# A change to a kernel

A Trainium2 kernel in raw Bass. Each change is traced through the code before it is run; then its result is given, and at the end why.

## The inputs

From the reference program:

~~~python
D_MODEL = 2048
BATCH = 1
SEQ = 256
DEPTH = 1
DEC_BATCH = 8
DEC_SEQ = 1
PAST_LEN = 1024
PAGE_SIZE = 128
M_HEADS = 4
M_DK = 256
M_DV = 256
M_CHUNK = 64
A_HEADS = 16
A_KV_HEADS = 4
A_HEAD_DIM = 64
A_GROUP = A_HEADS // A_KV_HEADS
WINDOW = 128
A_BLOCK = WINDOW
M_QK_W = M_HEADS * M_DK
M_V_W = M_HEADS * M_DV
A_Q_W = A_HEADS * A_HEAD_DIM
A_KV_W = A_KV_HEADS * A_HEAD_DIM
SPLIT_SIZES = (M_QK_W, M_QK_W, M_V_W, M_V_W, M_HEADS, M_HEADS, A_Q_W, A_KV_W, A_KV_W)
IN_COLS = 2 * M_QK_W + 2 * M_V_W + 2 * M_HEADS + A_Q_W + 2 * A_KV_W
MIX_WIDTH = M_V_W + A_Q_W
N_GROUPS = 4
EXPERTS_PER_GROUP = 8
N_EXPERTS = N_GROUPS * EXPERTS_PER_GROUP
TOP_K = 2
D_EXPERT = 512
MOE_BLOCK = 128
PLE_DIM = 256
EPS = 1e-6
kernel_name = 'hymba_mlstm_swa_hmoe_step'
_drawn_inputs = setup_inputs
def setup_inputs(seed: int = 0) -> dict:
    key = jax.random.key(seed)
    ks = jax.random.split(key, 32)
    f32 = jnp.float32
    def nrm(k, shape, scale):
        return jax.random.normal(k, shape, f32) * scale
    D = D_MODEL
    return {
        'x_prompt': nrm(ks[0], (BATCH, SEQ, D), 1.0),
        'x_sample': nrm(ks[1], (DEC_BATCH, DEC_SEQ, D), 1.0),
        'p_prompt': nrm(ks[2], (DEPTH, BATCH, SEQ, PLE_DIM), 1.0),
        'p_sample': nrm(ks[3], (DEPTH, DEC_BATCH, DEC_SEQ, PLE_DIM), 1.0),
        'state_mlstm_C': nrm(ks[4], (DEPTH, DEC_BATCH, M_HEADS, M_DV, M_DK), 0.1),
        'state_mlstm_n': nrm(ks[5], (DEPTH, DEC_BATCH, M_HEADS, M_DK), 0.5),
        'state_mlstm_m': nrm(ks[6], (DEPTH, DEC_BATCH, M_HEADS), 1.0),
        'state_swa_k': nrm(ks[7], (DEPTH, DEC_BATCH, WINDOW, A_KV_HEADS, A_HEAD_DIM), 1.0),
        'state_swa_v': nrm(ks[8], (DEPTH, DEC_BATCH, WINDOW, A_KV_HEADS, A_HEAD_DIM), 1.0),
        'g_mix': 1.0 + nrm(ks[9], (DEPTH, D), 0.05),
        'w_in': nrm(ks[10], (DEPTH, D, IN_COLS), D ** -0.5),
        'b_igate': nrm(ks[11], (DEPTH, M_HEADS), 0.1),
        'b_fgate': 3.0 + 3.0 * jax.random.uniform(ks[12], (DEPTH, M_HEADS), f32),
        'g_mh': 1.0 + nrm(ks[13], (DEPTH, M_V_W), 0.05),
        'attn_sinks': nrm(ks[14], (DEPTH, A_HEADS), 0.5),
        'w_out': nrm(ks[15], (DEPTH, MIX_WIDTH, D), MIX_WIDTH ** -0.5),
        'g_ffn': 1.0 + nrm(ks[16], (DEPTH, D), 0.05),
        'w_router_g': nrm(ks[17], (DEPTH, D, N_GROUPS), D ** -0.5),
        'b_router_g': nrm(ks[18], (DEPTH, N_GROUPS), 0.01),
        'w_router_e': nrm(ks[19], (DEPTH, D, N_EXPERTS), D ** -0.5),
        'b_router_e': nrm(ks[20], (DEPTH, N_EXPERTS), 0.01),
        'w_gate': nrm(ks[21], (DEPTH, N_EXPERTS, D, D_EXPERT), D ** -0.5),
        'w_up': nrm(ks[22], (DEPTH, N_EXPERTS, D, D_EXPERT), D ** -0.5),
        'w_down': nrm(ks[23], (DEPTH, N_EXPERTS, D_EXPERT, D), D_EXPERT ** -0.5),
        'g_ple': 1.0 + nrm(ks[24], (DEPTH, D), 0.05),
        'w_ple_gate': nrm(ks[25], (DEPTH, D, D), D ** -0.5),
        'w_ple_proj': nrm(ks[26], (DEPTH, PLE_DIM, D), PLE_DIM ** -0.5),
        'g_final': 1.0 + nrm(ks[27], (D,), 0.05),
    }
def setup_inputs(seed=0):
    import zlib
    import numpy as np
    out = dict(_drawn_inputs(seed))
    spreads = {}
    factors = {'attn_sinks': 4.213, 'b_router_g': 3.329, 'b_router_e': 3.255, 'g_ple': 6.6}
    for name, (base, spread) in spreads.items():
        noise = np.random.default_rng([zlib.crc32(name.encode()), seed]).standard_normal(out[name].shape)
        drawn = base * np.exp(spread * noise) if base else spread * noise
        out[name] = __import__('jax').numpy.asarray(drawn.astype(out[name].dtype))
    for name, factor in factors.items():
        out[name] = (out[name] * factor).astype(out[name].dtype)
    return out
~~~

## The kernel

This version passes the check below. Parts that the changes do not touch are left out, as marked.

~~~python
from collections import namedtuple
from contextlib import ExitStack
import numpy as np
import concourse.bass as bass
from concourse import mybir
F32 = mybir.dt.float32
F32R = mybir.dt.float32r
I32 = mybir.dt.int32
ALU = mybir.AluOpType
ACT = mybir.ActivationFunctionType
AX = mybir.AxisListType.X
P = 128
D = 2048
KD = D // P
SEQ, NS = 256, 8
NT = SEQ + NS
TILES = ((0, P), (P, P), (SEQ, NS))
MH, DK = 4, 256
AH, KV, HD = 16, 4, 64
WIN = 128
NG, NE, EPG = 4, 32, 8
# ... lines 22 to 27 left out
GW = 512
CK = 4
NCH = KD // CK
SLOTS = 32
# ... lines 32 to 35 left out
EK = 8
EI = 2
ECH = 3 * EI
# ... lines 39 to 56 left out
    def link(ins):
        engine.wait_ge(counted.sem, counted.inc(ins))
# ... lines 59 to 62 left out
        self.ps = ctx.enter_context(nc.psum_tensor("ps", [P, 8, 512], F32))
# ... lines 64 to 76 left out
    def sb(self, name, shape, dt=F32, ctx=None):
        return (ctx or self.ctx).enter_context(self.nc.sbuf_tensor(name, shape, dt))
# ... lines 79 to 81 left out
    g, c, _ = core.chunks[q]
    G = core.groups[g]
    if q >= NCH:
        used, _, last = core.chunks[q - NCH]
# ... lines 86 to 90 left out
    src = weight_group(G.weights, slice(G.col, G.col + GW))[:, k:k + CK, :]
    sp.dma_start(core.raw[:, q % NCH, :].rearrange("p (k c) -> p k c", k=CK), src).then_inc(core.raw_landed[q % NCH], 16)
def wait_copied(core, engine, g, j):
    own = core.groups[g].banks[j]
# ... lines 95 to 97 left out
    nc, ps = core.nc, core.ps
    g, c, last = core.chunks[q]
# ... lines 100 to 120 left out
def act_banks(core, act, g, dst, func=ACT.Copy):
# ... lines 122 to 129 left out
            core.nc.vector.tensor_copy(dst(j), core.ps[:, j, 0:NT]).then_inc(core.copied["V"], 1)
def mix_project(core, w, hT, mixT, pT, m, ctx):
    nc, ps = core.nc, core.ps
    S = lambda name, shape, dt=F32: core.sb(name, shape, dt, ctx)
    wg8 = core.wg8
    raw_h = mixT
    xT = pT[:, MV0:MV0 + KD, :]
# ... lines 137 to 154 left out
    core.first_spent = range(min(x.num for x in q.values()), max(x.num for x in q.values()) + 1)
    first, after = 0, core.first_chunk[A_GROUPS]
# ... lines 157 to 341 left out
                V.tensor_tensor(pT[:, GROUP_TILES[0] + j, :], ps[:, j, 0:NT], r_wide[:], ALU.mult).then_inc(core.copied["V"], 1)
# ... lines 343 to 391 left out
    nc, ps = core.nc, core.ps
    S = lambda name, shape, dt=F32: core.sb(name, shape, dt, ctx)
# ... lines 394 to 400 left out
    spread = S("spread", [AH, P])
# ... lines 402 to 406 left out
    first, after = core.first_chunk[A_GROUPS], core.first_chunk[A_GROUPS + X_GROUPS]
# ... lines 408 to 415 left out
    core.spent = range(min(x.num for x in q.values()), max(x.num for x in q.values()) + 1)
# ... lines 417 to 457 left out
            def project(n):
                project_chunk(core, pe, hT, first + n)
# ... lines 460 to 652 left out
    src = w["state_mlstm_C"][0, b].rearrange("h (v p) k -> p (h v) k", p=P)
    sp.dma_start(cst[:, b % C_SLOTS, :].rearrange("p (t k) -> p t k", k=DK), src).then_inc(core.state_landed[b % C_SLOTS], 16)
def mlstm(core, w, out, hT, pT, mixT, m, ctx):
    nc, ps = core.nc, core.ps
    S = lambda name, shape, dt=F32: core.sb(name, shape, dt, ctx)
# ... lines 658 to 672 left out
    junk = S("junk", [P, DK])
# ... lines 674 to 678 left out
    core.last_spent = range(min(x.num for x in q.values()), max(x.num for x in q.values()) + 1)
    first_group = A_GROUPS + X_GROUPS
    first, after = core.first_chunk[first_group], core.first_chunk[first_group + 2 + O_GROUPS]
# ... lines 682 to 684 left out
    with nc.Block() as block:
# ... lines 686 to 765 left out
            def project(n):
                project_chunk(core, pe, hT if first + n < gates_out else mixT, first + n)
# ... lines 768 to 868 left out
        def _(act):
# ... lines 870 to 921 left out
            nc.scalar.activation(vd[:, 0:4, :], ps[:, 4, 480:512].rearrange("p (h b) -> p h b", h=MH), ACT.Sqrt,
                                 scale=1.0 / DK, bias=core.eps[:]).then_inc(q["m_root"], 1)
            partial(3)
        @block.vector
        def _(dve):
# ... lines 927 to 1018 left out
            dve.sem_inc(q["m_hh"], 1)
# ... lines 1020 to 1042 left out
                o = num[:].rearrange("p (h v) b -> p v h b", v=2)[:, v]
                link(V.tensor_tensor(o, o, vd[:, 0:4, :], ALU.mult))
            link(V.tensor_tensor(num[:], num[:], core.gcols[:, 16:24].rearrange("p (j o) -> p j o", o=1).to_broadcast([P, 8, NS]),
                                 ALU.mult))
# ... lines 1047 to 1053 stand in the diff
    nc, ps = core.nc, core.ps
    pe.wait_ge(shared["hot_ready"], p + 1)
    for m in range(6):
        last = nc.tensor.matmul(ps[:, 4, 0:2 * NE], rt["hot"][:, m, :], rt["choice"][:, m].rearrange("p e c -> p (e c)"),
                                start=(m == 0), stop=(m == 5))
    last.then_inc(shared["table_done"], 1)
def one_hot(core, dve, rt, shared, rank):
    core.nc.vector.tensor_tensor(rt["hot"][:], rt["slot"][:].rearrange("p (o s) -> p o s", o=1).to_broadcast([P, 6, P]),
                                 rank.rearrange("p (m o) -> p m o", o=1).to_broadcast([P, 6, P]), ALU.is_equal
                                 ).then_inc(shared["hot_ready"], 1)
def slot_index(core, dve, rt, shared, p):
    V = core.nc.vector
    dve.wait_ge(shared["table_done"], p + 1)
    table = core.ps[:, 4, 0:2 * NE].rearrange("p (e c) -> p e c", c=2)
    V.tensor_scalar(rt["none"][:], table, 0.0, 4 * NONE, ALU.is_equal, ALU.mult).then_inc(shared["idx_step"], 1)
# ... lines 1069 to 1098 stand in the diff
    S = lambda name, shape, dt=F32: core.sb(name, shape, dt, ctx)
    tail = core.tail
    NL, WIDE = NG + NE, 64
    oT = S("oT", [P, KD, NT])
    wr = S("wr", [P, KD, WIDE])
    br = S("br", [P, NL])
    both_halves = S("logit_fold", [P, NL])
    lT = S("logits_T", [P, NT])
# ... lines 1107 to 1113 stand in the diff
    valid = S("valid", [P, 1])
    ids = S("ids", [P, 6, 2])
    spread = S("slot_spread", [SLOTS, P])
    ss, r = S("ffn_ss", [P, 3, 4]), S("ffn_r", [P, 3])
    junk, exp_first = S("ffn_junk", [P, GW]), S("exp_first", [P, 1])
# ... lines 1119 to 1127 stand in the diff
    def turned_rows(t):
        return part[:].rearrange("p k t -> p (k t)").rearrange("p (g c) -> p g c", g=4)[:, :, t * GW:(t + 1) * GW]
    def pool(pool):
        link = chain(pool, core.pool_chain)
        G = nc.gpsimd
        pool.sem_clear(core.last_spent)
        link(G.memset(wr[:], 0.0))
        pool.sem_inc(q["r_wr_clear"], 1)
        pool.wait_ge(q["r_xT"], 16)
        for k in range(8):
            G.tensor_tensor(part[:, k, :], part[:, k, :], oT[:, k, :], ALU.add).then_inc(q["r_added"], 1)
        pool.wait_ge(q["r_wr_landed"], 32)
        link(G.tensor_tensor(wr[:], wr[:], core.gcols[:, 24:40].rearrange("p (k o) -> p k o", o=1).to_broadcast([P, KD, WIDE]),
                             ALU.mult))
# ... lines 1142 to 1158 stand in the diff
        link(G.affine_select(out=valid[:], in_=valid[:], compare_op=ALU.is_gt, fill=0.0, base=NS, pattern=[[0, 1]],
                             channel_multiplier=-1))
        link(G.memset(lg[:, 2, :], 0.0))
        link(G.memset(core.pinT[:, :, SEQ:], 0.0))
        link(G.iota(rt["slot"][:].rearrange("p (a s) -> p a s", a=4), pattern=[[0, 4], [1, SLOTS]], base=0, channel_multiplier=0,
                    allow_small_or_imprecise_dtypes=True))
        for i in range(2):
# ... lines 1166 to 1168 left out
            link(G.tensor_scalar(ids[:, 3 * i + 2, :], ids[:, 3 * i + 2, :], valid[:], None, ALU.mult))
        link(G.iota(rt["level"][:], pattern=[[SLOTS, PASSES]], base=0, channel_multiplier=0, allow_small_or_imprecise_dtypes=True))
        link(G.memset(both_halves[:], 0.0))
        for h in range(2):
            own = slice(h * WIDE, h * WIDE + 32)
# ... lines 1174 to 1180 stand in the diff
            link(G.tensor_copy(rt["fold"][own, :], core.ident[own, own]))
            link(G.tensor_copy(spread[:, own], core.ident[0:SLOTS, 0:SLOTS]))
            link(G.memset(rt["quarter"][own, :], float(b - 4)))
            same = tail["same"][own, :].rearrange("p (b s) -> p b s", b=4)
# ... lines 1185 to 1195 stand in the diff
            sp.dma_start(dst, src).then_inc(core.expert_landed[at], 16)
        sp.dma_start(oT[:], core.xT_rows.rearrange("p (k t) -> p k t", k=KD)).then_inc(q["r_xT"], 16)
# ... lines 1198 to 1204 stand in the diff
        for t, (t0, n) in enumerate(TILES):
            src = w["p_prompt"][0, 0, t0:t0 + n, :] if t < 2 else w["p_sample"][0].rearrange("b s d -> (b s) d")
            sp.dma_start(pin[0:n, t, :], src).then_inc(q["r_pin"], 16)
# ... lines 1208 to 1216 left out
        sp.wait_ge(core.proj_done, 4 * (first_group + 4))
        sp.dma_start(core.wp, w["w_ple_proj"][0].rearrange("(k p) c -> p k c", p=P)).then_inc(q["r_wp"], 16)
        item(1)
# ... lines 1220 to 1228 stand in the diff
        def logits(g):
            if g == 0:
                pe.wait_ge(q["r_wr"], 1)
            for k in range(4 * g, 4 * g + 4):
                own = slice(k % 2 * WIDE, (k % 2 + 1) * WIDE)
                last = nc.tensor.matmul(ps[own, 7, 0:NT], wr[:, k, :], oT[:, k, :], start=(k < 2), stop=(k >= KD - 2))
            if g == 3:
                last.then_inc(q["r_logits"], 1)
        pe.sem_inc(shared["chunk_used"], ECH)
        pe.sem_inc(shared["x_turned"], 1)
        for g in range(4):
            project_chunk(core, pe, mixT, first + 2 * g)
            if g:
                turn(g - 1)
                logits(g - 1)
# ... lines 1244 to 1321 stand in the diff
        link(V.tensor_reduce(r[:], ss[:], AX, ALU.add))
        V.tensor_scalar(r[:], r[:], 1.0 / D, EPS, ALU.mult, ALU.add).then_inc(q["r_mean"], 1)
        dve.wait_ge(q["r_root"], 1)
        link(V.reciprocal(r[:], r[:]))
        V.tensor_copy(r[shifted, 2:3], r[0:NS, 2:3]).then_inc(q["r_scale"], 1)
        dve.wait_ge(q["r_folded"], 1)
        dve.wait_ge(q["r_br"], 32)
        dve.wait_ge(q["r_const"], 1)
        for t, (_, n) in enumerate(TILES):
            link(V.scalar_tensor_tensor(lg[0:n, t, :], ps[0:n, 0, t * NL:(t + 1) * NL], r[0:n, t:t + 1], br[0:n, :], ALU.mult, ALU.add))
        gl, le = lg[:, :, 0:NG], lg[:, :, NG:NL]
        def first_max(src, n, top, onehot, tmp, down):
            link(V.tensor_reduce(top, src, AX, ALU.max))
            link(V.tensor_tensor(tmp, src, wide(top, n), ALU.is_equal))
            link(V.tensor_tensor(tmp, tmp, over(down[:], n), ALU.mult))
            link(V.tensor_reduce(c[:, 9, :], tmp, AX, ALU.max))
            link(V.tensor_tensor(onehot, tmp, wide(c[:, 9, :], n), ALU.is_equal))
        first_max(gl, NG, c[:, 0, :], b4[:], a[:], down4)
        link(V.tensor_scalar(b4[:], b4[:], 1.0, BIG, ALU.subtract, ALU.mult))
# ... lines 1341 to 1362 stand in the diff
        dve.wait_ge(q["r_exp1"], 1)
        link(V.tensor_reduce(c[:, 1, :], a[:], AX, ALU.add))
        link(V.reciprocal(c[:, 2, :], c[:, 1, :]))
        dve.wait_ge(q["r_exp2"], 1)
        link(V.tensor_scalar(c[:, 6, :], c[:, 5, :], 1.0, None, ALU.add))
        link(V.reciprocal(c[:, 7, :], c[:, 6, :]))
        link(V.tensor_tensor(rt["wt"][:, 0, :], c[:, 7, :], c[:, 2, :], ALU.mult))
        link(V.tensor_tensor(rt["wt"][:, 1, :], rt["wt"][:, 0, :], c[:, 5, :], ALU.mult))
        dve.sem_inc(q["r_wt"], 1)
    return {"pool": pool, "sync": sync, "tensor": tensor, "scalar": scalar, "vector": vector}
def expert_chunk(core, w, m, i, e, at):
    rows = w[("w_gate", "w_up", "w_down")[m]][0]
    rows = rows.rearrange("e (i p k) c -> e i p (k c)", i=EI, p=P)
# ... lines 1376 to 1380 left out
def experts(core, w, rt, rows, ydram, routing, q, ctx):
    nc, ps = core.nc, core.ps
    S = lambda name, shape, dt=F32: core.sb(name, shape, dt, ctx)
    xe, xT, gu, yq, fold = rt["xe"], rt["xT"], rt["gu"], rt["yq"], rt["fold"]
    sig, hid = S("sig", [P, 4, SLOTS]), S("hid", [P, 4, SLOTS])
    moved = S("rank_moved", [P, 6])
    tail = core.tail
# ... lines 1388 to 1392 left out
    GATE, UP, XB, GB, YB = 0, 1, 2, 3, 4
# ... lines 1394 to 1404 left out
    with nc.Block() as block:
        @block.sync
        def _(sp):
            def load(e, n):
                for at in range(ECH):
                    sp.wait_ge(q["chunk_used"], n * ECH + (at + 1))
                    src, dst = expert_chunk(core, w, at // EI, at % EI, e, at)
                    sp.dma_start(dst, src).then_inc(landed[at], 16)
# ... lines 1413 to 1419 left out
            for a in range(4):
                src = core.x_res[0:NS, 2, :].rearrange("s (g a c) -> s a g c", g=4, a=4)
                sp.dma_start(tail["xs"][a * SLOTS:a * SLOTS + NS, :].rearrange("s (g c) -> s g c", g=4), src[:, a]
                             ).then_inc(tail["xs_landed"], 16)
            passes(sp, body)
# ... lines 1425 to 1453 stand in the diff
                    V.tensor_scalar(moved[:], rt["rank"][:], rt["level"][:, bass.ds(p, 1)], None, ALU.subtract
                                    ).then_inc(q["rank_moved"], 1)
# ... lines 1456 to 1461 stand in the diff
                    dve.wait_ge(q["sig_ready"], n + 1)
                    V.tensor_tensor(hid[:], ps[:, GB, 0:4 * SLOTS].rearrange("p (k s) -> p k s", k=4), sig[:], ALU.mult
                                    ).then_inc(q["h_step"], 1)
                    dve.wait_ge(q["h_step"], n + 1)
                    V.tensor_tensor(hid[:], ps[:, GB, 4 * SLOTS:8 * SLOTS].rearrange("p (k s) -> p k s", k=4), hid[:], ALU.mult
                                    ).then_inc(q["h_ready"], 1)
# ... lines 1468 to 1473 stand in the diff
        def _(pe):
            def x_turn(ix):
                pe.wait_ge(q["gathered"], ix * 16 + 16)
                pe.sem_inc(q["pe_tick"], 1)
                by_row = xe[:].rearrange("s (r k) -> s k r", k=EK)
                quarters = core.ident[:].rearrange("p (i h s) -> p h i s", i=EI, h=2)
                for k in range(EK):
                    for h in range(2):
                        last = nc.tensor.matmul(ps[h * 64:(h + 1) * 64, XB, k * 64:(k + 1) * 64], by_row[:, k, :],
                                                quarters[:, h], start=True, stop=True)
                last.then_inc(q["x_turned"], 1)
            def project(m, i, n):
                pe.wait_ge(landed[m * EI + i], n * 16 + 16)
                for k in range(EK):
                    own = slice(k % 4 * SLOTS, (k % 4 + 1) * SLOTS)
                    last = nc.tensor.matmul(ps[own, (GATE, UP)[m], :], xT[:, k, i * SLOTS:(i + 1) * SLOTS],
                                            chunk(m * EI + i)[:, k * GW:(k + 1) * GW], start=(i == 0 and k < 4),
                                            stop=(i == EI - 1 and k >= 4))
                last.then_inc(q["chunk_used"], 1)
            def folded(m, n):
                pe.wait_ge(q["gu_copied"], 2 * n + (m + 1))
                for j in range(4):
                    last = nc.tensor.matmul(ps[:, GB, (m * 4 + j) * SLOTS:(m * 4 + j + 1) * SLOTS],
                                            gu[:, m, :].rearrange("p (i r k) -> p i k r", i=EI, k=2)[:, j // 2, j % 2], fold[:], start=True, stop=True)
                last.then_inc(q[("gate_folded", "up_folded")[m]], 1)
            def down(n):
                pe.wait_ge(q["h_ready"], n + 1)
                for i in range(EI):
                    pe.wait_ge(landed[2 * EI + i], n * 16 + 16)
                    for k in range(2):
                        for a in range(4):
                            last = nc.tensor.matmul(ps[a * SLOTS:(a + 1) * SLOTS, YB, :], hid[:, 2 * i + k, :],
# ... lines 1506 to 1532 stand in the diff
                pool.wait_ge(sem, value)
                pool.sem_inc(q["pool_tick"], 1)
            def gather(column, ix):
                wait(q["x_turned"], ix + 1)
                nc.gpsimd.tensor_copy(gi[:], idx[:, column, 0]).then_inc(q["gather_idx"], 1)
                wait(q["gather_idx"], ix + 1)
                pool.indirect_dma_start(out=xe[:], out_offset=None, in_=rows4,
                                        in_offset=bass.IndirectOffsetOnAxis(ap=gi[:, 0:1], axis=0),
                                        bounds_check=4 * NT - 1, oob_is_err=False).then_inc(q["gathered"], 16)
            def scatter(column, iy):
# ... lines 1543 to 1545 left out
                pool.indirect_dma_start(out=y4, out_offset=bass.IndirectOffsetOnAxis(ap=si[:, 0:1], axis=0),
                                        in_=yq[:], in_offset=None,
                                        bounds_check=8 * NT - 1, oob_is_err=False).then_inc(q["y_stored"], 16)
            def body(p):
                wait(q["idx_ready"], p + 1)
                if isinstance(p, int):
                    pool.wait_ge(q["rows_stored"], 48)
                gather(slice(0, 1), p * (NE + 1))
                if isinstance(p, int):
# ... lines 1555 to 1557 left out
                    pool.sem_inc(q["xs_clear"], 1)
# ... lines 1559 to 1564 left out
                pool.sem_inc(q["pass_done"], 1)
            routing["pool"](pool)
            passes(pool, body)
def tail_stage(core, w, rt, ydram, out_p, out_s, ctx):
    nc, ps = core.nc, core.ps
    S = lambda name, shape, dt=F32: core.sb(name, shape, dt, ctx)
    tail = core.tail
    xs, yb, ybs, wts, pp, pps = (tail[n] for n in ("xs", "yb", "ybs", "wts", "pp", "pps"))
    gain_row = core.gain_row
    xT = core.more[:, 0:2, :].rearrange("p a (k t) -> p (a k) t", t=SEQ)
    xsT = S("gate_xsT", [P, KD, SLOTS])
    gate = S("gate", [P, 3, GW])
    junk = S("gate_junk", [P, GW])
    gain_s = S("gain_s", [P, GW])
    ss, roots = S("gate_ss", [P, 3, 4]), S("gate_roots", [P, 3])
# ... lines 1580 to 1592 left out
    with nc.Block() as block:
        @block.gpsimd
        def _(pool):
# ... lines 1596 to 1601 left out
        def _(sp):
            def rows(t, part):
# ... lines 1604 to 1630 left out
            gain = w["g_final"].rearrange("(o d) -> o d", o=1)
# ... lines 1632 to 1643 left out
            for a in range(4):
                dst = out_s.rearrange("b s (g a c) -> (b s) a g c", g=4, a=4)[:, a]
# ... lines 1646 to 1652 left out
        def _(pe):
# ... lines 1654 to 1725 left out
        def _(act):
            def take(m):
# ... lines 1728 to 1730 left out
                for k in range(4):
                    kk = 4 * part + k
                    ins = nc.scalar.activation(xT[:, kk, t * P:(t + 1) * P], ps[:, 6 + m % 2, k * P:(k + 1) * P], ACT.Copy,
                                               scale=core.gcols[:, 40 + kk:41 + kk])
                ins.then_inc(q["xT_copied"], 1)
            def square(m):
                kind, part = early[m]
                src = xs if kind == SMP else core.x_res[:, tile[kind], part * GW:(part + 1) * GW]
                if m:
                    act.wait_ge(q["t_squared"], m)
                else:
                    act.wait_ge(q["t_gain"], 1)
                act.wait_ge(q["x_added"], m + 1)
                nc.scalar.activation(junk[:], src, ACT.Square, accum_out=ss[:, kind, part:part + 1]).then_inc(q["t_squared"], 1)
# ... lines 1745 to 1757 left out
            for n, (g, kind) in enumerate(order):
# ... lines 1759 to 1763 left out
                if kind == SMP:
                    src, dst = ps[:, 4 + g % 2, 0:P], gate[:, kind, 0:P]
                else:
                    src, dst = ps[:, 2 * tile[kind] + g % 2, :], gate[:, kind, :]
# ... lines 1768 to 1782 left out
        def _(dve):
            link = chain(dve, core.dve_chain)
            V = nc.vector
            def add(m):
                kind, part = early[m]
                if kind == SMP:
                    dve.wait_ge(q["t_landed_s"], 128)
                    x, rows, weights = xs, ybs, [wts[:, i:i + 1] for i in range(2)]
                else:
                    t = tile[kind]
                    dve.wait_ge(q[f"t_landed{t}{part}"], 16)
                    own = slice(part * GW, (part + 1) * GW)
                    x, rows, weights = core.x_res[:, t, own], yb[:, t, :, own], [rt["wt"][:, i, t:t + 1] for i in range(2)]
# ... lines 1796 to 1805 left out
            bank = ps[:, 6, :].rearrange("p (k s) -> p k s", s=SLOTS)
# ... lines 1807 to 1817 left out
            for n, (g, kind) in enumerate(order):
                dve.wait_ge(q["gate_ready"], n + 1)
                if kind == SMP:
                    own = slice(g * P, (g + 1) * P)
                    o, p, x, gain, dst = gate[:, kind, 0:P], pps[:, own], xs[:, own], gain_s[:, own], ys[:, own]
                else:
                    t, own = tile[kind], slice(g * GW, (g + 1) * GW)
                    o, p, x, gain, dst = gate[:, kind, :], pp[:, t, own], core.x_res[:, t, own], gain_row[:, own], y[t][:, own]
# ... lines 1826 to 1830 left out
                V.tensor_tensor(dst, x, gain, ALU.mult).then_inc(q["y_weighted"], 1)
# ... lines 1832 to 1854 left out
def build(nc, w, out):
    with ExitStack() as ctx:
        core = Core(nc, ctx, projection_groups(w))
        core.raw = core.sb("raw", [P, RAW, 2048])
        core.x_res = core.sb("x_res", [P, 3, D])
        core.gain_row = core.sb("gain_row", [P, D])
        core.state_landed = [core.sem(f"state_landed{i}") for i in range(C_SLOTS)]
        rows = nc.dram_tensor("ffn_rows", (NT, D), F32, kind="Internal").ap()
        ydram = nc.dram_tensor("expert_rows", (2 * NT, D), F32, kind="Internal").ap()
        core.xT_rows = nc.dram_tensor("x_turned", (P, KD * NT), F32, kind="Internal").ap()
        core.amax_rows = nc.dram_tensor("amax_rows", (MH, SEQ), F32, kind="Internal").ap()
        core.kq_rows = nc.dram_tensor("kq_rows", (NS, 2 * MH * DK), F32, kind="Internal").ap()
        core.ident, core.ones = core.sb("ident", [P, P]), core.sb("ones", [P, P])
        core.upper, core.gcols = core.sb("upper", [P, P]), core.sb("gcols", [P, 56])
        core.eps, core.grows = core.sb("eps", [P, 1]), core.sb("grows", [56, P])
        core.more = core.sb("more", [P, RAW, 2048])
# ... lines 1871 to 1883 left out
                mlstm(core, w, out, hT, pT, mixT, m, s)
        core.expert_landed = [core.sem(f"expert_landed{i}") for i in range(ECH)]
        rt = {"slot": core.sb("slot", [P, P]), "level": core.sb("level", [P, PASSES]), "wt": core.sb("wt_tok", [P, 2, 3]),
# ... lines 1887 to 1893 stand in the diff
        rt["xT"] = flat[:, 1024:1536].rearrange("p (k s) -> p k s", k=EK)
        rt["yq"] = flat[:, 1536:2048]
        core.pinT = core.sb("pinT", [P, 2, SEQ + SLOTS])
        core.tail = {"xs": flat[:, 2048:2560], "ybs": flat[:, 2560:3584].rearrange("p (i c) -> p i c", i=2),
                     "pps": core.sb("pps", [P, GW]), "pp": core.wp,
                     "yb": core.more[:, 2:6, :].rearrange("p (t i) d -> p t i d", i=2),
                     "wts": core.sb("wts", [P, 2]), "same": core.sb("same", [P, P]), "xs_landed": core.sem("xs_landed")}
        with ExitStack() as s:
            shared = dispatch_sems(core)
# ... lines 1903 to 1927 left out
~~~

## The check

Each version is built for the chip and then run in the instruction-level simulator with its race detector on. The run must end, and the outputs must be finite and agree with the reference within bounds. A version can fail by a data race, a semaphore race, a deadlock, NaN or inf, wrong values, a read of memory that it has not written, or a refusal by the build. The simulator fills memory that was never written with NaN and refuses most reads of bytes that still belong to an earlier tile. The race detector takes semaphore waits and drains, with what follows from them, as order. Queue order serves between TensorE's matmuls and transposes, except in the row-tile case below; on another engine it does not order a compute instruction's write after an earlier compute instruction's read, whatever the distance. It also counts as data races, when nothing orders them, two engines on one PSUM bank and 32-partition quadrant, reads included; two matmuls from different row tiles of one tiling mode into one bank and quadrant; and two Pool instructions in which different Q7 cores both read or both write the same 16 partitions, the cores being counted from each operand's start partition. A wait on an engine's compute instruction covers its earlier compute instructions. Most reads of SBUF or PSUM bytes last written under another tensor's name are refused, padding included.

## Change 1, to the kernel above

~~~diff
--- before.py
+++ after.py
@@ -1047,7 +1047,7 @@
             link(V.tensor_tensor(mixT[:, 0:8, SEQ:NT], num[:], pT[:, MO0:MO0 + 8, SEQ:NT], ALU.mult))
 def dispatch_sems(core):
     names = ("chunk_used rank_moved hot_ready table_done idx_step idx_ready rows_stored flag_ready "
-             "gather_idx gathered x_turned x_copied gu_copied gate_folded up_folded sig_ready "
+             "gather_idx gathered x_turned x_copied gain_landed gu_copied gate_folded up_folded sig_ready "
              "h_step h_ready y_copied scatter_idx y_stored pass_done pool_tick pe_tick pp_ready pp_copied xs_clear").split()
     return {n: core.sem(n) for n in names}
 def slot_table(core, pe, rt, shared, p):
@@ -1069,30 +1069,34 @@
     V.tensor_scalar(rt["wide"][:], table, 4.0, rt["quarter"][:], ALU.mult, ALU.add).then_inc(shared["idx_step"], 1)
     dve.wait_ge(shared["idx_step"], p * 2 + 2)
     V.tensor_tensor(rt["idx"][:, 0:NE, :], rt["wide"][:], rt["none"][:], ALU.add).then_inc(shared["idx_ready"], 1)
+def ple_banks(g):
+    return (3, 1, 2) if g == 0 else (5, 6, 7)
 def ple_project(core, pe, shared, g):
     nc, ps = core.nc, core.ps
+    bank = ple_banks(g)
     for t in range(3):
         n = 3 * g + t
         if n >= 3:
             pe.wait_ge(shared["pp_copied"], n - 2)
         for k in range(2):
             if t < 2:
-                last = nc.tensor.matmul(ps[:, 5 + t, :], core.pinT[:, k, t * P:(t + 1) * P],
+                last = nc.tensor.matmul(ps[:, bank[t], :], core.pinT[:, k, t * P:(t + 1) * P],
                                         core.wp[:, k, g * GW:(g + 1) * GW], start=(k == 0), stop=(k == 1))
                 continue
             for a in range(4):
                 c = g * GW + a * P
-                last = nc.tensor.matmul(ps[a * SLOTS:(a + 1) * SLOTS, 7, 0:P], core.pinT[:, k, SEQ:],
+                last = nc.tensor.matmul(ps[a * SLOTS:(a + 1) * SLOTS, bank[2], 0:P], core.pinT[:, k, SEQ:],
                                         core.wp[:, k, c:c + P], start=(k == 0), stop=(k == 1))
         last.then_inc(shared["pp_ready"], 1)
 def ple_copy(core, act, shared, g):
     nc, ps, tail = core.nc, core.ps, core.tail
+    bank = ple_banks(g)
     act.wait_ge(shared["pp_ready"], 3 * g + 3)
     for t in range(3):
         if t < 2:
-            dst, src = core.wp[:, t, g * GW:(g + 1) * GW], ps[:, 5 + t, :]
+            dst, src = core.wp[:, t, g * GW:(g + 1) * GW], ps[:, bank[t], :]
         else:
-            dst, src = tail["pps"][:, g * P:(g + 1) * P], ps[:, 7, 0:P]
+            dst, src = tail["pps"][:, g * P:(g + 1) * P], ps[:, bank[2], 0:P]
         nc.scalar.activation(dst, src, ACT.Copy).then_inc(shared["pp_copied"], 1)
 def route(core, w, part, mixT, rt, rows, shared, ctx):
     nc, ps = core.nc, core.ps
@@ -1107,7 +1111,7 @@
     lg = S("lg", [P, 3, NL])
     a, b4 = S("ra", [P, 3, NG]), S("rb", [P, 3, NG])
     el, pick = S("el", [P, 3, NE]), S("pick", [P, 2, 3, NE])
-    both = S("both", [P, 3, NE])
+    both, before = S("both", [P, 4, NE]), S("before", [P, 3, NE])
     taken = rt["hot"][:].rearrange("p m s -> p (m s)")[:, 0:6 * NE].rearrange("p (m e) -> p m e", m=6)
     c = S("rc", [P, 10, 3])
     down4, down32 = S("down4", [P, NG]), S("down32", [P, NE])
@@ -1119,9 +1123,9 @@
     pin = S("pin", [P, 3, PLE])
     shifted = slice(32, 32 + NS)
     sample_rows = core.x_res[shifted, 2, :]
-    names = ("r_xT r_added r_ss r_gain r_wr_clear r_wr_landed r_wr r_br r_pin r_wp r_const r_squared r_turned r_taken r_logits "
-             "r_l_copied r_folded r_mean r_root r_scale r_gained r_scaled r_pin_turned r_pin_copied r_in1 r_in2 r_exp1 r_exp2 "
-             "r_rank r_ranked r_wt r_wts").split()
+    names = ("r_xT r_added r_ss r_wr_clear r_wr_landed r_wr r_br r_pin r_wp r_const r_squared r_turned r_taken r_taken1 r_logits "
+             "r_l_copied r_folded r_mean r_root r_scale r_scaled r_pin_turned r_pin_copied r_in1 r_in2 r_exp1 r_exp2 "
+             "r_rank r_before r_ranked r_wt r_wts").split()
     q = {n: core.sem(n) for n in names}
     first_group = A_GROUPS + X_GROUPS + 2 + O_GROUPS
     first = core.first_chunk[first_group]
@@ -1142,17 +1146,7 @@
         pool.sem_inc(q["r_wr"], 1)
         for k in range(8, KD):
             G.tensor_tensor(part[:, k, :], part[:, k, :], oT[:, k, :], ALU.add).then_inc(q["r_added"], 1)
-        pool.wait_ge(q["r_gain"], 16)
-        def gained(g):
-            for t, (_, n) in enumerate(TILES):
-                pool.wait_ge(q["r_taken"], 3 * g + t + 1)
-                own = slice(g * GW, (g + 1) * GW)
-                dst = turned_rows(t)[:, g, :] if t < 2 else sample_rows[:, own]
-                if t == 2:
-                    pool.wait_ge(q["r_gained"], 3 * g + 2)
-                G.tensor_tensor(dst, core.x_res[0:n, t, own], core.gain_row[0:n, own], ALU.mult).then_inc(q["r_gained"], 1)
-            pool.wait_ge(q["r_gained"], 3 * g + 3)
-        gained(0)
+        link(G.memset(both[:, 3, :], 0.0))
         link(G.iota(down4[:], pattern=[[-1, NG]], base=NG, channel_multiplier=0, allow_small_or_imprecise_dtypes=True))
         link(G.iota(down32[:], pattern=[[-1, NE]], base=NE, channel_multiplier=0, allow_small_or_imprecise_dtypes=True))
         link(G.memset(valid[:], 1.0))
@@ -1174,7 +1168,6 @@
             link(G.tensor_copy(both_halves[own, 0:32], core.ident[own, own]))
             own = slice(h * WIDE + 32, h * WIDE + 64)
             link(G.tensor_copy(both_halves[own, 32:NL], core.ident[own, own][:, 0:NL - 32]))
-        gained(1)
         link(G.memset(rt["xe"][:], 0.0))
         for b in range(4):
             own = slice(b * SLOTS, (b + 1) * SLOTS)
@@ -1185,11 +1178,6 @@
             link(G.tensor_copy(same, core.ident[own, own].rearrange("p (o s) -> p o s", o=1).to_broadcast([SLOTS, 4, SLOTS])))
         link(G.memset(rt["idx"][:, NE, :], int(4 * NONE)))
         pool.sem_inc(q["r_const"], 1)
-        gained(2)
-        gained(3)
-        pool.wait_ge(q["r_scale"], 1)
-        pool.wait_ge(q["r_gained"], 12)
-        G.tensor_scalar(sample_rows, sample_rows, r[shifted, 2:3], None, ALU.mult).then_inc(q["r_scaled"], 1)
     def sync(sp):
         def item(at):
             src, dst = expert_chunk(core, w, at // EI, at % EI, 0, at)
@@ -1198,7 +1186,7 @@
         sp.wait_ge(q["r_wr_clear"], 1)
         sp.dma_start(wr[:, :, 0:NG], w["w_router_g"][0].rearrange("(k p) c -> p k c", p=P)).then_inc(q["r_wr_landed"], 16)
         sp.dma_start(wr[:, :, NG:NL], w["w_router_e"][0].rearrange("(k p) c -> p k c", p=P)).then_inc(q["r_wr_landed"], 16)
-        sp.dma_start(core.gain_row[:], w["g_ffn"].to_broadcast([P, D])).then_inc(q["r_gain"], 16)
+        sp.dma_start(rt["gain"][:], w["g_ffn"][0].rearrange("(i p k) -> p i k", i=EI, p=P)).then_inc(shared["gain_landed"], 16)
         load_chunk(core, sp, first + NCH)
         sp.dma_start(br[:, 0:NG], w["b_router_g"].to_broadcast([P, NG])).then_inc(q["r_br"], 16)
         sp.dma_start(br[:, NG:NL], w["b_router_e"].to_broadcast([P, NE])).then_inc(q["r_br"], 16)
@@ -1220,9 +1208,10 @@
     def tensor(pe):
         def turn(g):
             wait_copied(core, pe, first_group + g, 3)
+            if g:
+                pe.wait_ge(q["r_taken"], 2 * g)
+                pe.wait_ge(q["r_taken1"], g)
             for t, (t0, n) in enumerate(TILES):
-                if g:
-                    pe.wait_ge(q["r_taken"], 3 * (g - 1) + t + 1)
                 for i in range(4):
                     last = nc.tensor.transpose(ps[0:n, 4 + t, i * P:(i + 1) * P], oT[:, 4 * g + i, t0:t0 + n], core.ident[:])
                 last.then_inc(q["r_turned"], 1)
@@ -1244,78 +1233,84 @@
             project_chunk(core, pe, mixT, first + 2 * g + 1)
         turn(3)
         logits(3)
+        pe.wait_ge(q["r_const"], 1)
+        pe.wait_ge(q["r_l_copied"], 1)
+        for t, (t0, n) in enumerate(TILES):
+            last = nc.tensor.matmul(ps[0:n, 0, t * NL:(t + 1) * NL], lT[:, t0:t0 + n], both_halves[:], start=True, stop=True)
+        last.then_inc(q["r_folded"], 1)
         pe.wait_ge(q["r_pin"], 48)
         for k in range(2):
             for t, (t0, n) in enumerate(TILES):
                 last = nc.tensor.transpose(ps[:, 1 + k, t0:t0 + n], pin[0:n, t, k * P:(k + 1) * P], core.ident[0:n, 0:n])
         last.then_inc(q["r_pin_turned"], 1)
-        pe.wait_ge(q["r_const"], 1)
-        pe.wait_ge(q["r_l_copied"], 1)
-        for t, (t0, n) in enumerate(TILES):
-            last = nc.tensor.matmul(ps[0:n, 0, t * NL:(t + 1) * NL], lT[:, t0:t0 + n], both_halves[:], start=True, stop=True)
-        last.then_inc(q["r_folded"], 1)
         pe.wait_ge(q["r_wp"], 16)
         pe.wait_ge(q["r_pin_copied"], 1)
-        pe.wait_ge(q["r_taken"], 12)
         ple_project(core, pe, shared, 0)
         pe.wait_ge(q["r_rank"], 1)
-        for t in range(3):
-            nc.tensor.matmul(ps[:, 3, t * NE:(t + 1) * NE], core.upper[:], both[:, t, :], start=True, stop=(t == 0))
-            for b in range(t):
-                nc.tensor.matmul(ps[:, 3, t * NE:(t + 1) * NE], core.ones[:], both[:, b, :], start=False, stop=(b == t - 1))
-        for t in range(3):
-            last = nc.tensor.matmul(ps[:, 3, 3 * NE:4 * NE], core.ones[:], both[:, t, :], start=(t == 0), stop=(t == 2))
-        last.then_inc(q["r_ranked"], 1)
+        nc.tensor.matmul(ps[:, 0, P:2 * P], core.upper[:], both[:].rearrange("p t e -> p (t e)"), start=True, stop=False)
+        pe.wait_ge(q["r_before"], 1)
+        nc.tensor.matmul(ps[:, 0, P + NE:2 * P], core.ones[:], before[:].rearrange("p t e -> p (t e)"), start=False, stop=True
+                         ).then_inc(q["r_ranked"], 1)
+        pe.wait_ge(q["r_taken"], 8)
         slot_table(core, pe, rt, shared, 0)
         pe.wait_ge(q["r_wt"], 1)
-        nc.tensor.matmul(ps[:, 0, 256:258], spread[:], rt["wt"][0:SLOTS, :, 2], start=True, stop=True).then_inc(q["r_wts"], 1)
-        ple_project(core, pe, shared, 1)
+        nc.tensor.matmul(ps[:, 7, 0:2], spread[:], rt["wt"][0:SLOTS, :, 2], start=True, stop=True).then_inc(q["r_wts"], 1)
     def scalar(act):
         link = chain(act, core.act_chain)
         act.wait_ge(q["r_ss"], 1)
         for g in range(4):
-            for t, (_, n) in enumerate(TILES):
+            own = slice(g * GW, (g + 1) * GW)
+            for t in (0, 2):
+                n = TILES[t][1]
                 act.wait_ge(q["r_turned"], 3 * g + t + 1)
-                square = nc.scalar.activation(junk[0:n, :], ps[0:n, 4 + t, :], ACT.Square, accum_out=ss[0:n, t, g:g + 1])
-                link(square)
+                link(nc.scalar.activation(junk[0:n, :], ps[0:n, 4 + t, :], ACT.Square, accum_out=ss[0:n, t, g:g + 1]))
             if g == 3:
                 act.sem_inc(q["r_squared"], 1)
                 act.wait_ge(q["r_mean"], 1)
                 nc.scalar.activation(r[:], r[:], ACT.Sqrt).then_inc(q["r_root"], 1)
-                nc.scalar.activation(exp_first[:], core.eps[:], ACT.Exp)
-            for t, (_, n) in enumerate(TILES):
-                nc.scalar.activation(core.x_res[0:n, t, g * GW:(g + 1) * GW], ps[0:n, 4 + t, :], ACT.Copy).then_inc(q["r_taken"], 1)
-        act.wait_ge(q["r_pin_turned"], 1)
-        act.wait_ge(q["r_const"], 1)
-        nc.scalar.activation(core.pinT[:, :, 0:NT], ps[:, 1:3, 0:NT], ACT.Copy).then_inc(q["r_pin_copied"], 1)
-        act.wait_ge(q["r_scale"], 1)
-        act.wait_ge(q["r_gained"], 12)
-        for t in range(2):
-            xn = turned_rows(t)
-            nc.scalar.activation(xn, xn, ACT.Copy, scale=r[:, t:t + 1]).then_inc(q["r_scaled"], 1)
-        act.wait_ge(q["r_scaled"], 3)
-        for t, (t0, n) in enumerate(TILES):
-            src = turned_rows(t) if t < 2 else sample_rows.rearrange("p (g c) -> p g c", g=4)
-            act.dma_start(rows[t0:t0 + n, :].rearrange("t (g c) -> t g c", g=4), src).then_inc(shared["rows_stored"], 16)
-        ple_copy(core, act, shared, 0)
+                act.wait_ge(q["r_const"], 1)
+                act.wait_ge(q["r_pin_turned"], 1)
+                nc.scalar.activation(core.pinT[:, :, 0:NT], ps[:, 1:3, 0:NT], ACT.Copy).then_inc(q["r_pin_copied"], 1)
+                act.wait_ge(q["r_scale"], 1)
+            for t in (0, 2):
+                n = TILES[t][1]
+                nc.scalar.activation(core.x_res[0:n, t, own], ps[0:n, 4 + t, :], ACT.Copy).then_inc(q["r_taken"], 1)
+        act.wait_ge(q["r_taken"], 8)
+        act.wait_ge(q["r_taken1"], 4)
+        for m, t in enumerate((1, 0, 2)):
+            t0, n = TILES[t]
+            xn = turned_rows(t) if t < 2 else sample_rows.rearrange("p (g c) -> p g c", g=4)
+            src = core.x_res[0:n, t, :].rearrange("p (g c) -> p g c", g=4)
+            nc.scalar.activation(xn, src, ACT.Copy, scale=r[0:n, t:t + 1]).then_inc(q["r_scaled"], 1)
+            act.wait_ge(q["r_scaled"], m + 1)
+            act.dma_start(rows[t0:t0 + n, :].rearrange("t (g c) -> t g c", g=4), xn).then_inc(shared["rows_stored"], 16)
         act.wait_ge(q["r_in1"], 1)
         nc.scalar.activation(a[:], a[:], ACT.Exp).then_inc(q["r_exp1"], 1)
         act.wait_ge(q["r_in2"], 1)
         nc.scalar.activation(c[:, 5, :], c[:, 5, :], ACT.Exp).then_inc(q["r_exp2"], 1)
+        ple_copy(core, act, shared, 0)
         act.wait_ge(q["r_wts"], 1)
-        nc.scalar.activation(tail["wts"][:], ps[:, 0, 256:258], ACT.Copy)
-        ple_copy(core, act, shared, 1)
+        nc.scalar.activation(tail["wts"][:], ps[:, 7, 0:2], ACT.Copy)
     def vector(dve):
         link = chain(dve, core.dve_chain)
         V = nc.vector
         wide = lambda row, n: row.rearrange("p (t o) -> p t o", o=1).to_broadcast([P, 3, n])
         over = lambda row, n: row.rearrange("p (o e) -> p o e", o=1).to_broadcast([P, 3, n])
         V.memset(ss[:], 1.0).then_inc(q["r_ss"], 1)
+        def square(g):
+            dve.wait_ge(q["r_turned"], 3 * g + 2)
+            rows1 = core.x_res[:, 1, g * GW:(g + 1) * GW]
+            V.tensor_copy(rows1, ps[:, 5, :]).then_inc(q["r_taken1"], 1)
+            dve.wait_ge(q["r_taken1"], g + 1)
+            link(V.tensor_tensor_reduce(core.gain_row[:, 0:GW], rows1, rows1, 1.0, 0.0, ALU.mult, ALU.add, ss[:, 1, g:g + 1]))
         for g in range(4):
+            if g:
+                square(g - 1)
             for j in range(4):
                 dve.wait_ge(q["r_added"], 4 * g + j + 1)
                 bank_done(core, dve, first_group + g, j)
                 V.tensor_tensor(oT[:, 4 * g + j, :], ps[:, j, 0:NT], part[:, 4 * g + j, :], ALU.add).then_inc(core.copied["V"], 1)
+        square(3)
         dve.wait_ge(q["r_logits"], 1)
         V.tensor_copy(lT[:], ps[:, 7, 0:NT]).then_inc(q["r_l_copied"], 1)
         dve.wait_ge(q["r_squared"], 1)
@@ -1341,22 +1336,27 @@
         for t in range(3):
             link(V.tensor_tensor(el[:, t, :].rearrange("p (g e) -> p g e", g=NG), le[:, t, :].rearrange("p (g e) -> p g e", g=NG),
                                  b4[:, t, :].rearrange("p (g o) -> p g o", o=1).to_broadcast([P, NG, EPG]), ALU.add))
-        first_max(el[:], NE, c[:, 3, :], pick[:, 0], both[:], down32)
+        first_max(el[:], NE, c[:, 3, :], pick[:, 0], both[:, 0:3, :], down32)
         link(V.scalar_tensor_tensor(el[:], pick[:, 0], -2.0 * BIG, el[:], ALU.mult, ALU.add))
-        first_max(el[:], NE, c[:, 4, :], pick[:, 1], both[:], down32)
-        link(V.tensor_tensor(both[:], pick[:, 0], pick[:, 1], ALU.add))
-        V.tensor_scalar(both[:, 2, :], both[:, 2, :], valid[:], None, ALU.mult).then_inc(q["r_rank"], 1)
+        first_max(el[:], NE, c[:, 4, :], pick[:, 1], both[:, 0:3, :], down32)
+        link(V.tensor_tensor(both[:, 0:3, :], pick[:, 0], pick[:, 1], ALU.add))
+        link(V.tensor_scalar(both[:, 2, :], both[:, 2, :], valid[:], None, ALU.mult))
+        dve.sem_inc(q["r_rank"], 1)
+        link(V.tensor_tensor(before[:, 1, :], both[:, 0, :], both[:, 1, :], ALU.add))
+        V.tensor_copy(before[:, 0, :], both[:, 0, :])
+        link(V.tensor_tensor(before[:, 2, :], before[:, 1, :], both[:, 2, :], ALU.add))
+        dve.sem_inc(q["r_before"], 1)
         V.tensor_tensor(a[:], gl, wide(c[:, 0, :], NG), ALU.subtract).then_inc(q["r_in1"], 1)
         V.tensor_tensor(c[:, 5, :], c[:, 4, :], c[:, 3, :], ALU.subtract).then_inc(q["r_in2"], 1)
         six = pick[:].rearrange("p i t e -> p (i t) e")
         for n in range(2):
             link(V.tensor_tensor(rt["choice"][:, :, :, n], six, ids[:, :, n:n + 1].to_broadcast([P, 6, NE]), ALU.mult))
         dve.wait_ge(q["r_ranked"], 1)
-        ranks = ps[:, 3, 0:3 * NE].rearrange("p (o e) -> p o e", o=1).to_broadcast([P, 2, 3 * NE])
+        ranks = ps[:, 0, P:P + 3 * NE].rearrange("p (o e) -> p o e", o=1).to_broadcast([P, 2, 3 * NE])
         link(V.tensor_tensor(taken.rearrange("p (i t) e -> p i (t e)", i=2), ranks, pick[:].rearrange("p i t e -> p i (t e)"), ALU.mult))
         link(V.tensor_reduce(rt["rank"][:], taken, AX, ALU.add))
         one_hot(core, dve, rt, shared, rt["rank"][:])
-        link(V.tensor_reduce(c[:, 8, 0:1], ps[:, 3, 3 * NE:4 * NE], AX, ALU.max))
+        link(V.tensor_reduce(c[:, 8, 0:1], ps[:, 0, P + 3 * NE:2 * P], AX, ALU.max))
         V.tensor_tensor(rt["flag"][:], c[0:1, 8, 0:1].to_broadcast([1, PASSES]), rt["level"][0:1, :], ALU.is_gt
                         ).then_inc(shared["flag_ready"], 1)
         slot_index(core, dve, rt, shared, 0)
@@ -1425,29 +1425,32 @@
             sp.wait_ge(tail["xs_landed"], 64)
         @block.scalar
         def _(act):
+            def expert(e, n):
+                act.wait_ge(q["chunk_used"], n * ECH + ECH + EI)
+                nc.scalar.activation(gu[:, 0, :], ps[:, GATE, :], ACT.Copy).then_inc(q["gu_copied"], 1)
+                act.wait_ge(q["gate_folded"], n + 1)
+                nc.scalar.activation(sig[:], ps[:, GB, 0:4 * SLOTS].rearrange("p (k s) -> p k s", k=4), ACT.Sigmoid
+                                     ).then_inc(q["sig_ready"], 1)
+                act.wait_ge(q["chunk_used"], n * ECH + ECH + 2 * EI)
+                nc.scalar.activation(gu[:, 1, :], ps[:, UP, :], ACT.Copy).then_inc(q["gu_copied"], 1)
             def body(p):
-                act.wait_ge(q["x_turned"], p * (NE + 1) + 2)
-                nc.scalar.activation(xT[:], ps[:, XB, :].rearrange("p (k s) -> p k s", k=EK), ACT.Copy
-                                     ).then_inc(q["x_copied"], 1)
-                with act.Fori(0, NE) as e:
-                    n = p * NE + e
-                    act.wait_ge(q["chunk_used"], n * ECH + ECH + EI)
-                    nc.scalar.activation(gu[:, 0, :], ps[:, GATE, :], ACT.Copy).then_inc(q["gu_copied"], 1)
-                    act.wait_ge(q["gate_folded"], n + 1)
-                    nc.scalar.activation(sig[:], ps[:, GB, 0:4 * SLOTS].rearrange("p (k s) -> p k s", k=4), ACT.Sigmoid
-                                         ).then_inc(q["sig_ready"], 1)
-                    act.wait_ge(q["chunk_used"], n * ECH + ECH + 2 * EI)
-                    nc.scalar.activation(gu[:, 1, :], ps[:, UP, :], ACT.Copy).then_inc(q["gu_copied"], 1)
-                    act.wait_ge(q["x_turned"], p * (NE + 1) + e + 3)
-                    nc.scalar.activation(xT[:], ps[:, XB, :].rearrange("p (k s) -> p k s", k=EK), ACT.Copy
-                                         ).then_inc(q["x_copied"], 1)
+                peeled = 3 if isinstance(p, int) else 0
+                for e in range(peeled):
+                    expert(e, e)
+                    ple_copy(core, act, q, e + 1)
+                with act.Fori(peeled, NE) as e:
+                    expert(e, p * NE + e)
             routing["scalar"](act)
             passes(act, body)
-            for g in (2, 3):
-                ple_copy(core, act, q, g)
         @block.vector
         def _(dve):
             V = nc.vector
+            gain = rt["gain"][:].rearrange("p i (k o) -> p k i o", o=1).to_broadcast([P, EK, EI, SLOTS])
+            def x_copy(ix):
+                dve.wait_ge(q["x_turned"], ix + 2)
+                V.tensor_tensor(xT[:].rearrange("p k (i s) -> p k i s", i=EI),
+                                ps[:, XB, :].rearrange("p (k i s) -> p k i s", k=EK, i=EI), gain, ALU.mult
+                                ).then_inc(q["x_copied"], 1)
             def body(p):
                 if not isinstance(p, int):
                     dve.wait_ge(q["pass_done"], p)
@@ -1456,6 +1459,9 @@
                     dve.wait_ge(q["rank_moved"], p)
                     one_hot(core, dve, rt, q, moved[:])
                     slot_index(core, dve, rt, q, p)
+                else:
+                    dve.wait_ge(q["gain_landed"], 16)
+                x_copy(p * (NE + 1))
                 with dve.Fori(0, NE) as e:
                     n = p * NE + e
                     dve.wait_ge(q["up_folded"], n + 1)
@@ -1468,6 +1474,7 @@
                     dve.wait_ge(q["chunk_used"], n * ECH + 2 * ECH)
                     dve.wait_ge(q["y_stored"], n * 16)
                     V.tensor_copy(yq[:], ps[:, YB, :]).then_inc(q["y_copied"], 1)
+                    x_copy(p * (NE + 1) + e + 1)
             routing["vector"](dve)
             passes(dve, body)
         @block.tensor
@@ -1506,27 +1513,32 @@
                                                     chunk(2 * EI + i)[:, k * D + a * GW:k * D + (a + 1) * GW],
                                                     start=(i + k == 0), stop=(i + k == EI))
                     last.then_inc(q["chunk_used"], 1)
+            def expert(p, e, n):
+                pe.wait_ge(q["x_copied"], p * (NE + 1) + e + 1)
+                project(0, 0, n)
+                project(0, 1, n)
+                project(1, 0, n)
+                folded(0, n)
+                project(1, 1, n)
+                folded(1, n)
+                down(n)
+                x_turn(p * (NE + 1) + e + 1)
             def body(p):
                 if not isinstance(p, int):
                     slot_table(core, pe, rt, q, p)
                 if not isinstance(p, int):
                     pe.wait_ge(q["x_copied"], p * (NE + 1))
+                if isinstance(p, int):
+                    pe.wait_ge(q["pp_copied"], 3)
                 x_turn(p * (NE + 1))
-                with pe.Fori(0, NE) as e:
-                    n = p * NE + e
-                    pe.wait_ge(q["x_copied"], p * (NE + 1) + e + 1)
-                    project(0, 0, n)
-                    project(0, 1, n)
-                    project(1, 0, n)
-                    folded(0, n)
-                    project(1, 1, n)
-                    folded(1, n)
-                    down(n)
-                    x_turn(p * (NE + 1) + e + 1)
+                peeled = 3 if isinstance(p, int) else 0
+                for e in range(peeled):
+                    expert(p, e, e)
+                    ple_project(core, pe, q, e + 1)
+                with pe.Fori(peeled, NE) as e:
+                    expert(p, e, p * NE + e)
             routing["tensor"](pe)
             passes(pe, body)
-            for g in (2, 3):
-                ple_project(core, pe, q, g)
         @block.gpsimd
         def _(pool):
             def wait(sem, value):
@@ -1887,7 +1899,7 @@
               "rank": core.sb("rank", [P, 6]), "choice": core.sb("choice", [P, 6, NE, 2]), "hot": core.sb("hot", [P, 6, P]),
               "none": core.sb("none", [P, NE, 2]), "wide": core.sb("wide", [P, NE, 2]), "idx": core.sb("idx", [P, NE + 1, 2], I32),
               "quarter": core.sb("quarter", [P, 1]), "flag": core.sb("flag", [1, PASSES], I32),
-              "fold": core.sb("fold", [P, SLOTS]), "xe": core.sb("xe", [P, GW])}
+              "fold": core.sb("fold", [P, SLOTS]), "gain": core.sb("ffn_gain", [P, EI, EK]), "xe": core.sb("xe", [P, GW])}
         core.wp = mixT[:].rearrange("p k t -> p (k t)")[:, 0:2 * D].rearrange("p (a c) -> p a c", a=2)
         flat = hT[:].rearrange("p k t -> p (k t)")
         rt["gu"] = flat[:, 0:1024].rearrange("p (m c) -> p m c", m=2)
~~~

### Trace

1. Hunks in order.
 - Semaphores: `gain_landed` joins the shared names. `r_gain` and `r_gained` go, `r_taken1` and `r_before` come.
 - PLE banks: group 0 uses 3, 1, 2 and later groups use 5, 6, 7.
 - `both` grows to [P,4,NE], and `before` is new.
 - Pool loses every `gained` block and the sample scaling, and zeroes `both[:, 3]`.
 - Sync loads `rt["gain"]` instead of `gain_row`.
 - PE: `turn` waits on two counters, the fold moves ahead of the pin transposes, the rank becomes two matmuls in bank 0, and the weights go to bank 7.
 - ACT squares and copies tiles 0 and 2, then scales and stores rows without the gain.
 - DVE takes tile 1 and uses `gain_row` as scratch.
 - Experts: `x_copy` moves to DVE with the gain, and PLE groups 1..3 go into three peeled experts.

2. Does the deferred gain hit the right feature? `by_row` splits a 512-wide quarter as r*8+k, and output partition is h*64+r. `quarters[:, h]` selects quarter 2i+h. So XB[p,k,i,s] holds feature i*1024 + h*512 + r*8 + k = i*1024 + p*8 + k. The load is `"(i p k) -> p i k"`, the same index, and the view is `p k i o`. Stored rows are x*r. Logits never use the rows; they use `wr`, already scaled by `core.gcols[:, 24:40]`. The values agree.

3. Is `x_copy` legal and initialised? Its inputs are one PSUM and one SBUF tensor, both from partition 0, with output [P,8,2,32] in SBUF. The gain has free steps 1, 8, 0: three free dimensions. The Trainium skill gives the tensor-tensor layout three 3-D patterns, and takes partitions from a separate channel count, so three free dimensions fit. `dve.wait_ge(q["gain_landed"], 16)` precedes the first read, and one DMA supplies 16.

4. Turn/take cycle by hand.
 - g=0: PE turns group 0 after group 0's bank 3 is copied; DVE `square(0)` waits `r_turned` 2, then increments `r_taken1` to 1, then adds group 1.
 - g=1: `turn(1)` needs `r_taken` 2 and `r_taken1` 1. Neither needs group 2.
 - g=3: `turn(3)` needs 6 and 3. `square(2)` ran before group 3's adds, so no cycle forms. `square(3)` waits `r_turned` 11, which `turn(3)` gives.
 - ACT waits for 3g+1 and 3g+3, which are tiles 0 and 2. Totals are 8 and 4, matching the final waits.

5. DVE writes `ss[:, 1, g]` after its own memset, whose `r_ss` DVE never waits on. Is that unordered? `dve.wait_ge(q["r_taken1"], g + 1)` waits on a later DVE compute instruction, and a wait on an engine's compute instruction covers its earlier compute instructions. That same wait orders the copy of `rows1` before the reduce reads it. The scratch writes into `gain_row` are serialised by `link`. ACT's `ss` columns are disjoint. `tensor_tensor_reduce` gets scale 1, start 0, multiply, add and a [P,1] sum. No printed line outside the diff confirms its argument order; a residual risk.

6. The g=3 handshake. DVE does `square(3)`, waits `r_logits`, copies `lT`, and waits `r_squared`. ACT gives `r_squared` after tile 2, then waits `r_mean`, which DVE gives next. ACT then waits `r_const`; Pool no longer waits on ACT for it. For `r_pin_turned` PE needs `r_l_copied` and the three pin loads. ACT then waits `r_scale`, which DVE gives before `r_folded`. No cycle.

7. Row scaling. ACT writes into `part` through `turned_rows`; has DVE finished reading `part`? `r_taken1` 4 follows the group 3 adds on DVE, so it covers them, and those adds each waited `r_added`, so Pool's writes are covered too. Sample: source partitions 0..7, destination 32..39, scale `r[0:n, 2]` on the source's partitions. Each DMA waits `r_scaled` m+1, and three give the 48 Pool waits for.

8. Rank arithmetic. The first matmul gives U·both for blocks 0..3, block 3 being zero from Pool before `r_const`. The second adds ones·before to columns 160..255: both0 to block 1, both0+both1 to block 2, all three to block 3. These are the old ranks and total. `before[:, 0]` is unlinked, but the linked write after it covers it before `sem_inc(q["r_before"])`. `first_max` scratch stays in `both[:, 0:3, :]`.

9. Bank 0. The rank's `start=True` clears the bank's written bits; the fold's data in 0:108 is retained and was already read, since linked reads precede `r_rank`. The second matmul finds bits set and adds. Columns 128:160 never see `stop=True`. The Trainium skill says the last flag behaves as 0x0 and that a synchronised mid-group read is allowed; DVE waits `r_ranked`. Whether the simulator objects to the missing stop cannot be settled from these lines, but the stated written-bit behaviour gives right data.

10. Other early banks.
 - Banks 1 and 2: `ple_project(0)` waits `r_pin_copied`, so ACT's read is over.
 - Bank 3: `turn(3)` waited its copy.
 - Bank 4: slot table waits `r_taken` 8.
 - Bank 7: `lT` was copied before the fold, so the two-column weight matmul is safe.
 - Bank 5: DVE's last read precedes `r_rank`.
 - Banks 1..3 reused by experts: `pe.wait_ge(q["pp_copied"], 3)` stands before `x_turn(0)`.

11. Peeled experts.
 - After expert 0 PE runs group 1, n=3,4,5, waiting 1,2,3: already met. Does it overwrite bank 7 under ACT's `wts` read? Expert 0 waited `gu_copied`, a later ACT instruction, so the read is covered.
 - After expert 1, group 2 waits 4,5,6, exactly the copies of banks 5, 6, 7.
 - After expert 2, group 3 waits 7,8,9, and `ple_copy` waits `pp_ready` 12.
 - `ple_copy` overwrites only its own group's columns of `wp` after all three products. ACT's wait for group 1 needs PE past expert 0 only; ACT has already served that expert.

12. x counts. `x_turned` starts at 1, so copy ix waits ix+2. PE's expert e waits `x_copied` e+1 before the next turn overwrites XB. DVE reaches `x_copy(e+1)` after `y_copied`, so a scatter is not held. Copy e+1 overwrites `xT` only after a turn issued behind all projections of e, and TensorE completes in order. For e=31 the wait is 34, given by turn 32. Each pass makes 33 copies, so a dynamic pass's offset p*33 holds. DVE's pass 0 `Fori` begins at 0 while PE and ACT peel 3; the sum is 32 on all.

13. Pool's removed waits: remaining constants are each linked, and the unlinked adds share start partition 0 with the memset. SBUF growth is 128+384+64 = 576 bytes per partition; the total cannot be formed. Semaphores grow by one net.

14. Weighing. No printed line yields a race, a cycle or a wrong value. The riskiest new access is the bank 0 rank accumulation over the former logits bank; `r_rank`, sent after every linked logit read, closes it. The residual doubts are the missing stop flag on 128:160 and the reduce call's form. The forecast is that the version passes.

Verdict before the run: it passes the check (chance of passing: 80 in 100).

### Result

The version passed the check. It also gave the right result on a Trainium2 chip.

## Why change 1 passed

A near version failed with a data race:

~~~text
PsumBankConflict: PSUM bank conflict (core 0): PE WRITE(ps) and the earlier Activation READ(ps) both use PSUM bank 0, partitions 0-31, and nothing orders them: the earlier instruction is Activation instruction #235 and engine PE is only synchronized with Activation instructions through #234.
Prior Instruction I-3325 : ACT Activation wait:S[r_wts]>=1 out=[dt.float32@wts_set:[[2, 128], [1, 2]]] in=[dt.float32@ps_set+256:[[4096, 128], [1, 2]], 0, 1, 0] func=ActivationFunctionType.Copy 
[cut]
~~~

From that version to this one:

~~~diff
--- before.py
+++ after.py
@@ -1255,5 +1255,5 @@
         slot_table(core, pe, rt, shared, 0)
         pe.wait_ge(q["r_wt"], 1)
-        nc.tensor.matmul(ps[:, 0, 256:258], spread[:], rt["wt"][0:SLOTS, :, 2], start=True, stop=True).then_inc(q["r_wts"], 1)
+        nc.tensor.matmul(ps[:, 7, 0:2], spread[:], rt["wt"][0:SLOTS, :, 2], start=True, stop=True).then_inc(q["r_wts"], 1)
     def scalar(act):
         link = chain(act, core.act_chain)
@@ -1285,11 +1285,11 @@
             act.wait_ge(q["r_scaled"], m + 1)
             act.dma_start(rows[t0:t0 + n, :].rearrange("t (g c) -> t g c", g=4), xn).then_inc(shared["rows_stored"], 16)
-        ple_copy(core, act, shared, 0)
         act.wait_ge(q["r_in1"], 1)
         nc.scalar.activation(a[:], a[:], ACT.Exp).then_inc(q["r_exp1"], 1)
         act.wait_ge(q["r_in2"], 1)
         nc.scalar.activation(c[:, 5, :], c[:, 5, :], ACT.Exp).then_inc(q["r_exp2"], 1)
+        ple_copy(core, act, shared, 0)
         act.wait_ge(q["r_wts"], 1)
-        nc.scalar.activation(tail["wts"][:], ps[:, 0, 256:258], ACT.Copy)
+        nc.scalar.activation(tail["wts"][:], ps[:, 7, 0:2], ACT.Copy)
     def vector(dve):
         link = chain(dve, core.dve_chain)
@@ -1529,4 +1529,6 @@
                 if not isinstance(p, int):
                     pe.wait_ge(q["x_copied"], p * (NE + 1))
+                if isinstance(p, int):
+                    pe.wait_ge(q["pp_copied"], 3)
                 x_turn(p * (NE + 1))
                 peeled = 3 if isinstance(p, int) else 0
~~~

The easiest break is a PSUM bank handed from routing to the experts while ACT still reads it.

The near version put the sample weights in `ps[:, 0, 256:258]`. Bank 0 is also `GATE`, which `project(0, 0, n)` writes first in expert 0. The message names ACT's `Copy` waiting on `r_wts` as instruction #235, with PE ordered only through #234. #234 is likely the second `Exp`, reached through `r_exp2` and then `r_wt`. The PE write is likely the first `GATE` matmul (partitions 0-31).

Here the weights use `ps[:, 7, 0:2]`. PE next writes bank 7 in `ple_project(core, pe, q, e + 1)` after expert 0. That expert passed `pe.wait_ge(q["gu_copied"], 2 * n + (m + 1))`, met by a later ACT instruction, so the wait covers the weight copy.

Moving `ple_copy(core, act, shared, 0)` behind both `Exp` calls takes its reads of banks 3, 1 and 2 out of the coverage that `r_exp2` and `r_wt` gave. In expert 0 the `gu_copied` wait in `folded` would still cover bank 3 (`GB`), but `x_turn` writes bank 2 (`XB`) and `project(1, 0, n)` writes bank 1 (`UP`) before any such wait. `pe.wait_ge(q["pp_copied"], 3)` before `x_turn` restores it. This version without that wait was not run.

The deciding rule, that two engines on one bank and quadrant need an order, reads included, is in the message and in the Trainium skill's PSUM page. The run on the chip gave the right result.

The trace in hindsight. Step 11 decided it: it asks whether bank 7 is overwritten under ACT's `wts` read and closes on `gu_copied`. Step 10 finds the guard for banks 1 to 3. 

One gap: no step closes bank 0's handover to `GATE`. DVE's last reads there precede `x_copy(0)`, whose `x_copied` PE awaits, so it holds.

The pass settles step 9's doubt about the missing stop on 128:160 and step 5's about the form of `tensor_tensor_reduce`. Step 2 rests partly on `rows4`, whose definition is left out; step 13 leaves the space total unformed.

To carry over. When a small result shares a PSUM bank with the next stage, find the next writer of that bank on another engine and the wait that covers the last reader; when a copy is moved later on its queue, check again which wait covers it.
